# A change to a kernel

A Trainium2 kernel in Tile. Each change is traced through the code before it is run; then its result is given, and at the end why.

## The inputs

From the reference program:

~~~python
D_MODEL = 1024
BATCH = 1
SEQ = 1024
DEPTH = 1
DEC_BATCH = 8
DEC_SEQ = 1
PAST_LEN = 8192
PAGE_SIZE = 128
D_MIX = D_MODEL
D_GDN = D_MIX // 2
D_SGU = D_MIX - D_GDN
GDN_HEADS = 4
GDN_DK = D_GDN // GDN_HEADS
GDN_DV = D_GDN // GDN_HEADS
GDN_CHUNK = 64
CONV_W = 4
D_QKV = 3 * D_GDN
SGU_HEADS = 4
SGU_DH = D_SGU // SGU_HEADS
SGU_CHUNK = 128
D_FF = 4 * D_MODEL
D_PLE = 256
D_IN = D_QKV + D_GDN + 2 * GDN_HEADS + 2 * D_SGU
EPS = 1e-6
kernel_name = 'hybrid_gdn_chunkmlp_decode_step'
_first_inputs = setup_inputs
_narrow_inputs = setup_inputs
~~~

The reference program's inputs, by name, type and shape:

~~~text
x_prompt: float32 [1, 1024, 1024]
x_sample: float32 [8, 1, 1024]
state_conv: float32 [1, 8, 3, 1536]
state_gdn: float32 [1, 8, 4, 128, 128]
p_prompt: float32 [1, 1, 1024, 256]
p_sample: float32 [1, 8, 1, 256]
g_mix: float32 [1, 1024]
w_in: float32 [1, 1024, 3080]
w_conv: float32 [1, 4, 1536]
a_log: float32 [1, 4]
dt_bias: float32 [1, 4]
gdn_norm: float32 [1, 128]
sgu_ln_g: float32 [1, 512]
sgu_ln_b: float32 [1, 512]
w_s: float32 [1, 4, 128, 128]
b_s: float32 [1, 4, 128]
w_out: float32 [1, 1024, 1024]
g_ff: float32 [1, 1024]
w_up: float32 [1, 1024, 4096]
w_down: float32 [1, 4096, 1024]
g_ple: float32 [1, 1024]
w_ple: float32 [1, 256, 1024]
w_ple_gate: float32 [1, 1024, 1024]
g_final: float32 [1024]
~~~

## The kernel

This version passes the check below. Parts that the changes do not touch are left out, as marked.

~~~python
from contextlib import ExitStack
import concourse.bass as bass
import concourse.tile as tile
from concourse import mybir
from concourse._compat import with_exitstack
from concourse.masks import make_identity
F32 = mybir.dt.float32
F32R = mybir.dt.float32r
I32 = mybir.dt.int32
AF = mybir.ActivationFunctionType
ALU = mybir.AluOpType
AX = mybir.AxisListType
# ... lines 13 to 18 stand in the diff
D = 1024
KD = D // P
NH = 4
NU = T // P
DIN = 3080
DFF = 4096
DPLE = 256
EPS = 1e-6
PRI = 1000
# ... lines 28 to 37 stand in the diff
    tc: tile.TileContext,
    x_prompt,
    x_sample,
# ... lines 41 to 69 left out
):
    nc = tc.nc
    V, S, G, PE, SY = nc.vector, nc.scalar, nc.gpsimd, nc.tensor, nc.sync
    def pool(name, bufs=1, space=None):
        kw = {} if space is None else {"space": space}
        if space is not DRAM:
            kw["reuse_waits"] = "tile"
        return tc.tile_pool(name=name, bufs=bufs, **kw)
# ... lines 78 to 81 left out
    sr = ctx.enter_context(pool("sr"))
    sl = ctx.enter_context(pool("sl"))
    dram = ctx.enter_context(pool("dram", 1, DRAM))
    ident = cst.tile([P, P], F32, name="ident")
    make_identity(nc, ident)
    ones = cst.tile([P, P], F32, name="ones")
    G.memset(ones, 1.0)
    RA = [act.tile([P, NT], F32R, name=f"ra{i}") for i in range(16)]
# ... lines 90 to 98 left out
        S.activation(dst[0], src, AF.Copy, scale=gain)
        V.scalar_tensor_tensor(dst[1], in0=src, scalar=gain, in1=f32(dst[0]), op0=ALU.mult, op1=ALU.subtract)
    def load_w(src, hi_eng=S, lo_eng=V, prio=PRI):
        a, b = src.shape[1], src.shape[2]
        st = wst.tile([P, 1024], F32, tag="st", name="st")
        hi = wsp.tile([P, 1024], F32R, tag="whi", name="whi")
        lo = wsp.tile([P, 1024], F32R, tag="wlo", name="wlo")
        with tc.high_priority(prio):
            SY.dma_start(st.rearrange("p (a b) -> p a b", a=a), src)
            split(hi[:, :], lo[:, :], st[:, :], hi_eng, lo_eng)
        return hi.rearrange("p (a b) -> p a b", a=a), lo.rearrange("p (a b) -> p a b", a=a)
    gps = [None]
    def gemm_steps(whi, wlo, xs, evac, blocks=range(NB)):
        nk = len(whi)
        for n in blocks:
            o, w = BLK[n]
            ps = gps[0].tile([P, BW], F32, tag="g", name="g")
            for k in range(nk):
                xh, xl = xs[k][0][:, o : o + w], xs[k][1][:, o : o + w]
# ... lines 118 to 128 stand in the diff
    clock = [0.0]
    tasks = []
    def spawn(gen, delay=0.0):
        tasks.append([clock[0] + delay, gen])
    def wake():
        for t in list(tasks):
            while t in tasks and t[0] <= clock[0]:
# ... lines 136 to 147 left out
    def rsqrt(pl, out, a, tag):
        sh = list(a.shape)
        i = pl.tile(sh, I32, tag=tag + "i", name=tag + "i")
        t = pl.tile(sh, F32, tag=tag + "t", name=tag + "t")
        V.tensor_single_scalar(i, a.bitcast(I32), 1, ALU.logical_shift_right)
        V.tensor_scalar(i, i, -1, 0x5F3759DF, op0=ALU.mult, op1=ALU.add)
        r = i.bitcast(F32)
        for n in range(3):
            V.scalar_tensor_tensor(t, in0=r, scalar=-0.5, in1=a, op0=ALU.mult, op1=ALU.mult)
            V.tensor_mul(t, t, r)
            V.scalar_tensor_tensor(out if n == 2 else r, in0=t, scalar=1.5, in1=r, op0=ALU.add, op1=ALU.mult)
    xfm_d = dram.tile([KD, P, NT], F32, name="xfm_d")
    row_d = dram.tile([16, 1152], F32, name="row_d")
    gc_d = dram.tile([NH, T], F32, name="gc_d")
    rb_d = dram.tile([NH, T], F32, name="rb_d")
    inv_d = dram.tile([2, NH, 4, NU, 32, 32], F32, name="inv_d")
    ck_d = dram.tile([NH, NU, P, 5, P], F32, name="ck_d")
    us_d = dram.tile([32, P], F32, name="us_d")
    or_d = dram.tile([NH, P, T], F32, name="or_d")
    vs_d = dram.tile([NH, P, NT], F32, name="vs_d")
# ... lines 168 to 180 stand in the diff
            tg, nb = (("kt", 1), ("vt", 1), ("dt", 1), ("va", 1), ("at", 2), ("at", 2), ("sf", 2), ("sf", 2), ("kp", 1))[c]
            t = sr.tile([P, NT], F32, tag=tg, bufs=nb, name="xt")[:, :D]
            r = P if c < NU else TS
            SY.dma_start(t[:r], x_prompt[0, c * P : (c + 1) * P, :] if c < NU else x_sample[:, 0, :])
            xt.append((t, r, c))
# ... lines 186 to 191 left out
        units = [j * 512 + h * P for h in range(NH) for j in range(3)]
# ... lines 193 to 202 left out
        ps = prx.tile([P, 81], F32, tag="rB", bufs=1, name="vT")
# ... lines 204 to 208 left out
        triu = mc.tile([P, P], F32, name="triu")
        G.affine_select(triu, ones, pattern=[[1, P]], compare_op=ALU.is_ge, fill=0.0, base=0, channel_multiplier=-1)
        mneg = mc.tile([P, P], F32, name="mneg")
        V.tensor_scalar(mneg, triu, -1.0, 1e30, op0=ALU.add, op1=ALU.mult)
        nega = mc.tile([P, NH], F32, name="nega")
        SY.dma_start(nega, a_log[0].partition_broadcast(P))
        dtb = mc.tile([P, NH], F32, name="dtb")
# ... lines 216 to 221 stand in the diff
        for n, (o, w) in enumerate(BLK):
            c0, c1 = o // P, (o + w + P - 1) // P
            while len(xt) < min(c1 + 3, NU + 1):
                load_x(len(xt))
            for t, r, c in xt[c0:c1]:
                junk = pro.tile([P, D], F32, tag="junk", bufs=1, name="junk")
                S.activation(junk[:r], t[:r], AF.Square, accum_out=ssx[:r, c : c + 1])
            prio = tc.high_priority(2 * PRI)
            prio.__enter__()
            sc_ = slice(c0, c1)
# ... lines 232 to 241 left out
            for k in range(KD):
# ... lines 243 to 249 left out
                if k % 4 != 3:
                    S.copy(xf[:, :w], ps[:, :w])
                else:
                    V.tensor_copy(xf[:, :w], ps[:, :w])
                S.copy(RA[2 * k][:, o : o + w], xn[:, :w])
                (V if k % 4 == 1 else G).tensor_sub(RA[2 * k + 1][:, o : o + w], xn[:, :w], f32(RA[2 * k][:, o : o + w]))
                SY.dma_start(xfm_d[k, :, o : o + w], xf[:, :w])
        xs = [(RA[2 * k], RA[2 * k + 1]) for k in range(KD)]
        prx_cm.__exit__(None, None, None)
        pro_cm.__exit__(None, None, None)
# ... lines 260 to 265 stand in the diff
        gg = mc.tile([P, NH, 16], F32, name="gg")
        gc = mc.tile([P, 64], F32, name="gc")
        ngc = mc.tile([P, 32], F32, name="ngc")
        eg = mc.tile([P, 64], F32, name="eg")
        el = mc.tile([P, 32], F32, name="el")
# ... lines 271 to 276 stand in the diff
            S.copy(bgs.rearrange("p a b -> p (a b)"), zero)
            G.tensor_copy(bgs[:, :, 0:8], bgw)
            G.tensor_sub(bgs[:, :, 8:16], bgw, f32(bgs[:, :, 0:8]))
            bgt = sr.tile([16, NT], F32, tag="dt", name="bgt")
            for n, (o, w) in enumerate(BLK):
                ps = gps[0].tile([P, BW], F32, tag="g", name="g")
# ... lines 283 to 290 left out
        def gates(bgt):
# ... lines 292 to 322 left out
            PE.matmul(ps[:, 32:], lhsT=ones, rhs=gflat, start=True, stop=True)
            V.tensor_copy(gc, ps)
            V.tensor_scalar_mul(ngc, ps[:, :32], -1.0)
            S.activation(eg, gc, AF.Exp)
# ... lines 327 to 329 left out
            yield 0.6
            ps = pst("gcT", (32, P))
            PE.transpose(ps, gc[:, :32], ident)
# ... lines 333 to 338 stand in the diff
        tail = mc.tile([P, 12, 12], F32, name="tail")
        ainv = mc.tile([P, 1024], F32, name="ainv")
        xinv = mc.tile([P, 1024], F32, name="xinv")
        def gemm_units(*evacs):
            ws = []
            for _ in evacs:
                ws.append(wq[ui[0]])
# ... lines 346 to 353 left out
        def conv_in(j, h):
            pre = sl.tile([P, NT + 4], F32, tag="pre", bufs=2, name="pre")
            V.memset(pre[:, 0:3], 0.0)
            def evac(ps, n, o, w):
                S.copy(pre[:, 3 + o : 3 + o + w], ps[:, :w])
            return pre, evac
        def conv(j, h, pre, dst):
            m = j * NH + h
            S.activation(dst, pre[:, 0:T], AF.Copy, scale=cw[:, 0, m : m + 1])
            for t in range(1, 4):
# ... lines 364 to 370 stand in the diff
            conv(j, h, pre, dst)
        def transposes(src, u0, name, **kw):
            ps = pst(name, **kw)
            for a in range(4):
                PE.transpose(ps[:, a * P : (a + 1) * P], src[:, (u0 + a) * P : (u0 + a + 1) * P], ident)
# ... lines 376 to 433 stand in the diff
            with tc.high_priority(PRI):
                V.tensor_mul(at, at, dt)
            yield KK
            for u in range(0, NU, 2):
                ps = pst("kk")
                for a in range(2):
                    c = slice((u + a) * P, (u + a + 1) * P)
                    PE.matmul(ps[:, a * 256 : a * 256 + 256], lhsT=k[:, c], rhs=kq[:, :, c], start=True, stop=True)
                for a in range(2):
                    c = slice((u + a) * P, (u + a + 1) * P)
                    r = rk[:, u + a : u + a + 1]
                    V.scalar_tensor_tensor(at[:, c], in0=ps[:, a * 256 : a * 256 + P], scalar=r, in1=at[:, c],
                                           op0=ALU.mult, op1=ALU.mult)
# ... lines 447 to 454 stand in the diff
            for b in range(4):
                SY.dma_start(inv_d[0, h, b].rearrange("u s c -> s u c"),
                             at3[32 * b : 32 * b + 32, :, 32 * b : 32 * b + 32])
            SY.dma_start(ainv[hp, :], inv_d[0, h].rearrange("b u s c -> (b u) (s c)"))
            A = ainv[hp, :].rearrange("p (s c) -> p s c", c=32)
            X = xinv[hp, :].rearrange("p (i j) -> p i j", j=32)
            G.memset(xinv[hp, :], 0.0)
            G.memset(xinv[hp, :][:, 0:1024:33], 1.0)
            for j in range(31):
                m = 31 - j
                w = j + 1
                t = tn.tile([P, 256], F32, tag="it", bufs=2, name="it")
                tv = t[hp, : m * w].rearrange("p (i c) -> p i c", c=w)
                a = A[:, j, j + 1 :][:, :, None].to_broadcast([32, m, w])
                x = X[:, j : j + 1, :w].to_broadcast([32, m, w])
# ... lines 470 to 476 stand in the diff
            G.memset(sf, 0.0)
            G.memset(t64[0:64], 0.0)
            Q = [slice(32 * b, 32 * b + 32) for b in range(4)]
            td = [t64[Q[0], :, 0:32], t64[Q[1], :, 32:64], t64[Q[2], :, 0:32], t64[Q[3], :, 0:32]]
            for b in range(4):
                SY.dma_start(td[b], inv_d[1, h, b].rearrange("u i j -> i u j"))
            for b in range(4):
                V.transpose(sf3[Q[b], :, Q[b]], td[b])
# ... lines 485 to 579 stand in the diff
            V.tensor_mul(f, rq, rq)
            V.tensor_mul(oss, oss, f)
            V.tensor_scalar(oss, oss, 1.0 / P, EPS, op0=ALU.mult, op1=ALU.add)
            rsqrt(sm, f[:, :], oss[:, :], "ro")
            V.tensor_mul(f, f, rq)
            g["f"] = f
        def gdn_out(h):
            hi, lo = RA[8 + 2 * h], RA[9 + 2 * h]
            f = gs[h]["f"]
            for u0 in (0, 4, 8):
                w = 512 if u0 < 8 else TS
                cs = slice(u0 * P, u0 * P + w)
                z = tn.tile([P, 512], F32, tag="zt", bufs=2, name="zt")
                SY.dma_start(z[:, :w], zs_d[h, :, cs])
                if u0 < 8:
                    o = tn.tile([P, 512], F32, tag="sq", bufs=2, name="oh")
                    SY.dma_start(o, or_d[h, :, cs])
                    V.tensor_mul(v3(o), v3(o), f[:, u0 : u0 + 4, None].to_broadcast([P, 4, P]))
                    yield 4.0
                    ps = transposes(o, 0, "oT")
                else:
                    ps = og[:, h * TS : h * TS + TS]
                V.scalar_tensor_tensor(z[:, :w], in0=ps, scalar=gdnn, in1=z[:, :w], op0=ALU.mult, op1=ALU.mult)
# ... lines 603 to 618 stand in the diff
                conv(0, h, qp[0], kq[:, 1, :T])
                conv(1, h, kp[0], kq[:, 0, :T])
# ... lines 621 to 629 stand in the diff
                S.activation(t[:, o : o + w], ps[:, :w], func)
            yield from gemm_units(evac)
            SY.dma_start(dst, t)
# ... lines 633 to 643 stand in the diff
                    PE.transpose(ps[:11, b * P : b * P + P], tail[:, a * 4 + b, 0:11], ident)
                tr = sr.tile([11, 512], F32, tag="va", name="tr")
                V.tensor_copy(tr, ps[:11, :])
                SY.dma_start(conv_prompt[0, 0, :, a * 512 : a * 512 + 512], tr[0:3, :])
# ... lines 648 to 653 stand in the diff
                SY.dma_start(hist, state_conv[0, :, :, a * 512 : a * 512 + 512].rearrange("t j f -> (t j) f"))
                yield 3.0
                ps = pst("hT", (P, 96))
                for b in range(4):
                    m = a * 4 + b
                    PE.transpose(ps[:, b * 24 : b * 24 + 24], hist[:, b * P : (b + 1) * P], ident[:24, :24])
                V.tensor_copy(xx[:, a * 4 : a * 4 + 4, :, 0:3], ps.rearrange("p (m t j) -> p m t j", m=4, j=3))
            V.tensor_copy(xx[:, :, :, 3], tail[:, :, 3:11])
            sa = mc.tile([P, 3, NH, TS], F32, name="sa")
            sb = mc.tile([P, 3, NH, TS], F32, name="sb")
            saf = sa.rearrange("p j h t -> p (j h) t")
            sbf = sb.rearrange("p j h t -> p (j h) t")
            for j in range(4):
                wj = cw[:, j, :, None].to_broadcast([P, 12, TS])
                dst = saf if j == 0 else sbf
# ... lines 669 to 681 left out
            dq = mc.tile([P, 32], F32, name="dq")
            rsf = rs.rearrange("p a b -> p (a b)")
            V.tensor_scalar_add(rsf, ps[:, :64], 1e-6)
            rsqrt(mc, rsf, rsf, "rs")
# ... lines 686 to 688 left out
            V.tensor_mul(dq, dq, rs[:, 1, :])
            V.tensor_mul(kq_s[:, :, 0], sk_, rs[:, 1, :])
            V.tensor_mul(kq_s[:, :, 1], sq_, rs[:, 0, :])
# ... lines 692 to 698 stand in the diff
                    PE.matmul(ps[:, 2 * r : 2 * r + 2], lhsT=s0[:, t, :], rhs=kq_s[:, r, :], start=True, stop=True)
            btf = mc.tile([P, 32], F32, name="btf")
            V.tensor_copy(btf.rearrange("p (h t) -> p h t", h=NH), beta[:, :, NU:])
            so = mc.tile([P, 32, 2], F32, name="so")
            V.tensor_mul(so, ps.rearrange("p (r j) -> p r j", j=2), egf[:, :, None].to_broadcast([P, 32, 2]))
            su = mc.tile([P, 32], F32, name="su")
# ... lines 705 to 710 left out
            ps = pst("so", (P, 32))
            PE.matmul(ps, lhsT=ones, rhs=pr[:, 0, :], start=True, stop=True)
            V.tensor_scalar(rs[:, 0, :], ps, 1.0 / P, EPS, op0=ALU.mult, op1=ALU.add)
            rsqrt(mc, rs[:, 1, :], rs[:, 0, :], "rt")
            V.tensor_mul(og, og, rs[:, 1, :])
            yield 1.0
            ps = pst("uT", (32, P))
            PE.transpose(ps, su, ident)
            sur = mc.tile([32, P], F32, name="sur")
            V.tensor_copy(sur, ps)
# ... lines 721 to 743 stand in the diff
                vc = tn.tile([P, NH, P], F32, tag="sq", bufs=2, name="vc")
                SY.dma_start(vc[:, :, :r], vs_d[:, :, c * P : c * P + r].rearrange("j p c -> p j c"))
                yield 2.5
                for j in range(NH):
                    PE.transpose(ps[:r, j * P : j * P + P], vc[:, j, :r], ident)
                if c == NU:
                    vt = mc.tile([TS, 512], F32, name="vg8")
                else:
                    if c % 2 == 0:
                        vt2 = sr.tile([P, 2, 512], F32, tag=("kt", "vt", "dt", "va")[c // 2], name="vg")
                    vt = vt2[:, c % 2, :]
                st6 = sm.tile([P, 6], F32, tag="st6", name="st6")
                mv = sm.tile([P, 2], F32, tag="mv", name="mv")
                V.bn_stats(st6[:r], ps[:r])
                V.bn_aggr(mv[:r], st6[:r])
                rv = sm.tile([P, 1], F32, tag="rv", name="rv")
                V.tensor_scalar_add(mv[:r, 1:2], mv[:r, 1:2], EPS)
                rsqrt(sm, rv[:r], mv[:r, 1:2], "rl")
                V.tensor_scalar(vt[:r], ps[:r], mv[:r, 0:1], rv[:r], op0=ALU.subtract, op1=ALU.mult)
# ... lines 763 to 768 stand in the diff
                hs = slice(h * P, h * P + P)
                for c0 in (0, 4):
                    ps = pst("mx")
                    for a in range(4):
                        PE.matmul(ps[:, a * P : a * P + P], lhsT=vgs[c0 + a][:, hs], rhs=wsT[:, h, :], start=True, stop=True)
                    mt = tn.tile([P, 512], F32, tag="zt", bufs=2, name="mt")
                    V.tensor_add(v3(mt[:, :]), v3(ps[:, :]), bsb[:, h : h + 1, :].to_broadcast([P, 4, P]))
                    cs = slice(c0 * P, c0 * P + 512)
                    G.tensor_mul(us[h][:, cs], us[h][:, cs], mt)
                    yield 1.0
                ps = pst("ms", (P, TS))
                PE.matmul(ps, lhsT=vgs[NU][:TS, hs], rhs=i8[:, h, :], start=True, stop=True)
                V.scalar_tensor_tensor(us[h][:, T:NT], in0=ps, scalar=bsb[:, h, 0:1], in1=us[h][:, T:NT],
                                       op0=ALU.add, op1=ALU.mult)
        us = []
# ... lines 784 to 806 stand in the diff
                sv3 = load_s0(r4 // TS)
                G.tensor_mul(sv3, sv3, egf[:, r4 : r4 + 8, None].to_broadcast([P, 8, P]))
# ... lines 809 to 814 stand in the diff
            for _ in range(2):
                xk = sl.tile([P, 2, NT], F32, tag="kq", bufs=2, name="x1")
                X1 += [xk[:, 0, :], xk[:, 1, :]]
            X1 += [sl.tile([P, NT], F32, tag="fo", bufs=2, name="x1") for _ in range(2)]
            for m in range(KD):
                SY.dma_start(X1[m], xfm_d[m])
            RB = [sr.tile([P, NT], F32R, tag=t, bufs=b, name="rb")
                  for t, b in (("at", 2), ("at", 2), ("sf", 2), ("sf", 2), ("dt", 1), ("kp", 1), ("kt", 1), ("vt", 1))]
            XN = [(RA[2 * m], RA[2 * m + 1]) if m < 4 else (RB[2 * m - 8], RB[2 * m - 7]) for m in range(KD)]
            def out_half(half):
                xs = [(RA[8 * half + 2 * k], RA[8 * half + 2 * k + 1]) for k in range(4)]
                r0 = 512 * (1 - half)
                for m2 in range(4):
# ... lines 828 to 830 left out
                    for m in (2 * m2, 2 * m2 + 1):
                        c = slice((m % 2) * P, (m % 2) * P + P)
                        def evo(ps, n, o, w):
                            b = slice(o, o + w)
# ... lines 835 to 837 left out
                        yield from gemm_steps([whi[:, k, c] for k in range(4)], [wlo[:, k, c] for k in range(4)], xs, evo)
            def out_src(half, m):
                r0 = 512 * (1 - half)
# ... lines 841 to 850 stand in the diff
    wst2 = ctx.enter_context(pool("wst2"))
    gps[0] = ctx.enter_context(pool("psg2", 4, PSUM))
    pss = ctx.enter_context(pool("pss2", 4, PSUM))
# ... lines 854 to 866 left out
    def stage():
        n = len(staged)
        if n < len(plan):
            st = (wst if n % 2 else wst2).tile([P, 1024], F32, tag="st", name="st")
# ... lines 871 to 873 left out
    def halves():
        n = len(ready)
        if n < len(plan):
            hi = wsp.tile([P, 1024], F32R, tag="whi", name="whi")
            lo = wsp.tile([P, 1024], F32R, tag="wlo", name="wlo")
# ... lines 879 to 890 left out
    def unit(xs, evac, blocks=range(NB)):
# ... lines 892 to 901 left out
    def tok_stat(ss, power, chunks=range(NU + 1)):
        ps = pss.tile([P, 16], F32, tag="s2", name="ms")
# ... lines 904 to 914 left out
        else:
            rsqrt(tp, tok[:, :], tok[:, :], "rp")
        return tok
    def row_stat(ss, out, i, power):
        tok = tok_stat(ss, power)
        ps = pss.tile([P, P], F32, tag="s2", name="msT")
        PE.transpose(ps[:9, :], tok, ident)
        row = tp.tile([9, P], F32, tag="row", bufs=1, name="row")
# ... lines 923 to 934 stand in the diff
        for j in range(4):
            hi, lo = RA[8 + 2 * j], RA[9 + 2 * j]
            def evu(ps, n, o, w):
# ... lines 938 to 940 left out
                S.activation(hi[:, o : o + w], t[:, :w], AF.Square)
                V.tensor_mul(q[:, :w], t[:, :w], t[:, :w])
                V.tensor_sub(lo[:, o : o + w], q[:, :w], f32(hi[:, o : o + w]))
            unit(xs, evu)
            hs.append((hi, lo))
        for m2 in range(4):
            whi, wlo = next_w()
            for m in (2 * m2, 2 * m2 + 1):
                c = slice((m % 2) * P, (m % 2) * P + P)
                def evd(ps, n, o, w):
# ... lines 951 to 953 left out
                    (V if b == 7 else G).tensor_add(xv, xv, t[:, :w])
                    if b == 7:
# ... lines 956 to 961 stand in the diff
        SY.dma_start(st, w_ple[0, k * P : (k + 1) * P, :])
        split(wpl[k][0][:, :], wpl[k][1][:, :], st[:, :], S, V)
    pp = [(RA[8 + 2 * k], RA[9 + 2 * k]) for k in range(2)]
    for n, (o, w) in enumerate(BLK):
        pt = []
        for c in range(o // P, (o + w + P - 1) // P):
            t = tp.tile([P, DPLE], F32, tag="pt", bufs=4, name="pt")
            r = P if c < NU else TS
# ... lines 970 to 972 left out
            ps = pss.tile([P, 512], F32, tag="s2", name="pT")
# ... lines 974 to 981 left out
        ps = pss.tile([P, BW], F32, tag="s2", name="em")
# ... lines 983 to 995 left out
                ps = pss.tile([P, 512], F32, tag="s2", name="yT")
# ... lines 997 to 1003 left out
    for blocks in ((0, 1), (2,)):
        for m in range(KD):
            def evg(ps, n, o, w):
# ... lines 1007 to 1010 left out
                xv = X1[m][:, o : o + w]
                G.tensor_add(xv, xv, t[:, :w])
# ... lines 1013 to 1018 stand in the diff
    "dt_bias", "gdn_norm", "sgu_ln_g", "sgu_ln_b", "w_s", "b_s", "w_out", "g_ff", "w_up", "w_down", "g_ple", "w_ple",
    "w_ple_gate", "g_final",
]
_OUTS = [
    (1, T, D), (TS, 1, D), (1, 1, 3, 1536), (1, 1, NH, P, P), (1, TS, 3, 1536), (1, TS, NH, P, P), (1, TS, 1, 512),
]
def kernel(**inputs):
    import numpy as _np
    import concourse.bacc as _bacc
    import concourse.tile as _tile
    from concourse.bass_utils import run_bass_kernel_spmd as _run
    nc = _bacc.Bacc("TRN2", target_bir_lowering=False, num_devices=1)
    arrays, args = {}, []
    for name in _INS:
        a = _np.ascontiguousarray(inputs[name])
        arrays[f"in_{name}"] = a
# ... lines 1035 to 1041 stand in the diff
~~~

## The check

Each version is built for the chip and then run in the instruction-level simulator with its race detector on. The run must end, and the outputs must be finite and agree with the reference within bounds. A version can fail by a data race, a semaphore race, a deadlock, NaN or inf, wrong values, a read of memory that it has not written, or a refusal by the build. The simulator fills memory that was never written with NaN and refuses most reads of bytes that still belong to an earlier tile. Tile gives a tile its slot at its first write; tiles of one tag take their slots in the order in which the code first writes them, while other ready work may be reordered; a deadlock over slots is found when the kernel is built.

## Change 1, to the kernel above

~~~diff
--- before.py
+++ after.py
@@ -13,6 +13,7 @@
 PSUM = bass.MemoryType.PSUM
 DRAM = bass.MemoryType.DRAM
 P = 128
+mark = lambda *a: None
 T = 1024
 TS = 8
 NT = T + TS
@@ -28,10 +29,13 @@
 BLK = [(0, 384), (384, 384), (768, 264)]
 BW = 384
 NB = len(BLK)
-HOP = 1.1
-CONV = 12.0
+HOP = 0.9
+CONV = 9.0
 KK = 15.0
-RB_W = 5.0
+PP = 3
+MRG = 1.8
+INV = 49.0
+RB_W = 8.0
 @with_exitstack
 def trunk_step_kernel(
     ctx: ExitStack,
@@ -118,11 +122,10 @@
                 PE.matmul(ps[:, :w], lhsT=whi[k], rhs=xh, start=(k == 0), stop=False)
                 PE.matmul(ps[:, :w], lhsT=wlo[k], rhs=xh, start=False, stop=False)
                 PE.matmul(ps[:, :w], lhsT=whi[k], rhs=xl, start=False, stop=(k == nk - 1))
-                if k % 2 == 1:
-                    if k == nk - 1:
-                        with tc.high_priority(PRI):
-                            evac(ps, n, o, w)
-                    yield 6 * w * 0.000425
+                if k == nk - 1:
+                    with tc.high_priority(PRI):
+                        evac(ps, n, o, w)
+                yield 3 * w * 0.000425
     def gemm(whi, wlo, xs, evac, blocks=range(NB)):
         for _ in gemm_steps(whi, wlo, xs, evac, blocks):
             pass
@@ -168,13 +171,13 @@
     zs_d = dram.tile([NH, P, NT], F32, name="zs_d")
     with ExitStack() as mix:
         mc = mix.enter_context(pool("mc"))
-        gps[0] = mix.enter_context(pool("psg", 2, PSUM))
+        gps[0] = mix.enter_context(pool("psg", 6 - PP, PSUM))
         sm = mix.enter_context(pool("sm", 2))
-        def pst(name, shape=(P, 512), tag="pp", bufs=2):
+        def pst(name, shape=(P, 512), tag="pp", bufs=PP):
             return pss.tile(list(shape), F32, tag=tag, bufs=bufs, name=name)
         pro_cm = pool("pro")
         pro = pro_cm.__enter__()
-        prx_cm = pool("prx", 5, PSUM)
+        prx_cm = pool("prx", PP + 1, PSUM)
         prx = prx_cm.__enter__()
         xt = []
         def load_x(c):
@@ -216,6 +219,7 @@
         SY.dma_start(dtb, dt_bias[0].partition_broadcast(P))
         S.activation(nega, nega, AF.Exp)
         V.tensor_scalar_mul(nega, nega, -1.0)
+        mark(nc, 'x')
         ssx = pro.tile([P, 9], F32, name="ssx")
         V.memset(ssx, 1.0)
         rstd = pro.tile([P, 9], F32, name="rstd")
@@ -260,6 +264,7 @@
         tn = mix.enter_context(pool("tn", 3))
         pss = mix.enter_context(pool("pss", 1, PSUM))
         psc = mix.enter_context(pool("psc", 1, PSUM))
+        mark(nc, 'units')
         ui = [0]
         bgw = mc.tile([P, KD, 8], F32, name="bgw")
         beta = mc.tile([P, NH, 16], F32, name="beta")
@@ -271,6 +276,7 @@
         egs = mc.tile([P, NH, TS], F32, name="egs")
         SY.dma_start(bgw, w_in[0, :, 2048:2056].rearrange("(k p) m -> p k m", p=P), allow_slow_non_contiguous=True)
         def gate_inputs():
+            mark(nc, 'bg')
             bgs = sr.tile([P, KD, P], F32R, tag="kt", name="bgs")
             zero = sr.tile([P, KD * P], F32, tag="vt", name="zero")
             V.memset(zero, 0.0)
@@ -333,6 +339,7 @@
             gcr = mc.tile([32, P], F32, name="gcr")
             V.tensor_copy(gcr, ps)
             SY.dma_start(gc_d.rearrange("h (u c) -> (h u) c", c=P), gcr)
+            gated.append(1)
         def prefetch(i):
             if i < len(units):
                 wq.append(load_w(in_src(units[i]), prio=PRI))
@@ -364,7 +371,7 @@
                 V.scalar_tensor_tensor(dst, in0=pre[:, t : t + T], scalar=cw[:, t, m : m + 1], in1=dst,
                                        op0=ALU.mult, op1=ALU.add)
             S.activation(dst, dst, AF.Silu)
-            V.tensor_copy(tail[:, m, 0:11], pre[:, T : T + 11])
+            G.tensor_copy(tail[:, m, 0:11], pre[:, T : T + 11])
         def conv_unit(j, h, dst):
             pre, evac = conv_in(j, h)
             yield from gemm_units(evac)
@@ -376,58 +383,54 @@
             return ps
         def v3(ap):
             return ap.rearrange("p (u c) -> p u c", c=P)
-        def gdn_prep(h, kq, vf):
+        gs = {}
+        gated = []
+        scanned = []
+        def ck_put(h, j, t):
+            SY.dma_start(ck_d[h, :, :, j, :].rearrange("u p c -> p u c"), v3(t))
+        def gdn_gates(h, kq):
             q, k = kq[:, 1, :T], kq[:, 0, :T]
-            ktok = sr.tile([P, T], F32, tag="kt", name="ktok")
-            vtok = sr.tile([P, T], F32, tag="vt", name="vtok")
-            ss = sm.tile([P, 2, NU], F32, tag="ss", name="ss")
             hb = slice(h * NU, h * NU + NU)
-            bt = beta[:, h, :NU]
-            for u0 in (0, 4):
-                cs = slice(u0 * P, u0 * P + 512)
-                for j, src in ((0, k), (1, q)):
-                    ps = transposes(src, u0, "kT")
-                    sq = tn.tile([P, 512], F32, tag="sq", bufs=2, name="sq")
-                    S.activation(sq, ps, AF.Square)
-                    if j == 0:
-                        S.copy(ktok[:, cs], ps)
-                    V.tensor_reduce(ss[:, j, u0 : u0 + 4], v3(sq), axis=AX.X, op=ALU.add)
-                ps = transposes(vf, u0, "vT")
-                V.tensor_mul(v3(vtok[:, cs]), v3(ps), bt[:, u0 : u0 + 4, None].to_broadcast([P, 4, P]))
-                yield 1.5
-            SY.dma_start(ck_d[h, :, :, 0, :].rearrange("u p c -> p u c"), v3(vtok))
-            ssf = ss.rearrange("p a b -> p (a b)")
-            V.tensor_scalar_add(ssf, ssf, 1e-6)
-            rkq = sm.tile([P, 2, NU], F32, tag="rkq", bufs=4, name="rkq")
-            rsqrt(sm, rkq.rearrange("p a b -> p (a b)"), ssf, "rk")
-            rk = rkq[:, 0, :]
-            V.tensor_scalar_mul(rkq[:, 1, :], rkq[:, 1, :], P ** -0.5)
+            ck_put(h, 0, k)
+            dt = sr.tile([P, T], F32, tag="dt", name="dt")
+            SY.dma_start(dt, gc_d[h, :].partition_broadcast(P))
+            ps = pst("ss", (P, 16))
+            for j, src in ((0, k), (1, q)):
+                sq = []
+                for u0 in (0, 4):
+                    sq.append(tn.tile([P, 512], F32, tag="sq", bufs=2, name="sq"))
+                    S.activation(sq[-1], src[:, u0 * P : u0 * P + 512], AF.Square)
+                yield 1.0
+                for u in range(NU):
+                    PE.matmul(ps[:, j * NU + u : j * NU + u + 1], lhsT=sq[u // 4][:, u % 4 * P : u % 4 * P + P],
+                              rhs=ones[:, 0:1], start=True, stop=True)
+            ssf = sm.tile([P, 2 * NU], F32, tag="ss", name="ssf")
+            V.tensor_scalar_add(ssf, ps, 1e-6)
+            rkq = sm.tile([P, 2 * NU], F32, tag="rkq", bufs=4, name="rkq")
+            rsqrt(sm, rkq, ssf, "rk")
+            rk, rq = rkq[:, :NU], rkq[:, NU:]
+            V.tensor_scalar_mul(rq, rq, P ** -0.5)
             rkb = sm.tile([P, NU], F32, tag="rkb", name="rkb")
-            V.tensor_mul(rkb, rk, bt)
-            rke = sm.tile([P, NU], F32, tag="rke", name="rke")
-            V.tensor_mul(rke, rkb, eg[:, hb])
-            rkl = sm.tile([P, NU], F32, tag="rkl", name="rkl")
+            V.tensor_mul(rkb, rk, beta[:, h, :NU])
+            nrke = sm.tile([P, NU], F32, tag="nrke", bufs=4, name="nrke")
+            V.scalar_tensor_tensor(nrke, in0=rkb, scalar=-1.0, in1=eg[:, hb], op0=ALU.mult, op1=ALU.mult)
+            rkl = sm.tile([P, NU], F32, tag="rkl", bufs=4, name="rkl")
             V.tensor_mul(rkl, rk, el[:, hb])
+            gs[h] = dict(rq=rq, nrke=nrke, rkl=rkl)
             yield RB_W
             ps = pst("rbT", (NU, P))
             PE.transpose(ps, rkb, ident)
             rbr = sm.tile([NU, P], F32, tag="rbr", name="rbr")
             V.tensor_copy(rbr, ps)
             SY.dma_start(rb_d[h : h + 1, :].rearrange("o (u c) -> (o u) c", c=P), rbr)
-            kp = sr.tile([P, NT], F32, tag="kp", name="kp")
-            for t, r, j in ((kp[:, :T], rke, 1), (ktok[:, :], rkl, 3)):
-                V.tensor_mul(v3(t), v3(ktok[:, :]), r[:, :, None].to_broadcast([P, NU, P]))
-                SY.dma_start(ck_d[h, :, :, j, :].rearrange("u p c -> p u c"), v3(t))
             at = sr.tile([P, T], F32, tag="at", bufs=2, name="at")
             SY.dma_start(at, rb_d[h, :].partition_broadcast(P))
-            dt = sr.tile([P, T], F32, tag="dt", name="dt")
-            SY.dma_start(dt, gc_d[h, :].partition_broadcast(P))
-            qe = sr.tile([P, T], F32, tag="va", name="qe")
+            qe = sr.tile([P, NT], F32, tag="kp", name="qe")[:, :T]
             S.activation(qe, dt, AF.Exp)
             V.tensor_mul(qe, qe, q)
-            SY.dma_start(ck_d[h, :, :, 2, :].rearrange("u p c -> p u c"), v3(qe))
+            ck_put(h, 1, qe)
             with tc.high_priority(PRI):
-                G.tensor_add(v3(dt[:, :]), v3(dt[:, :]), mneg[:, None, :].to_broadcast([P, NU, P]))
+                V.tensor_add(v3(dt[:, :]), v3(dt[:, :]), mneg[:, None, :].to_broadcast([P, NU, P]))
             for u in range(NU):
                 c = slice(u * P, u * P + P)
                 S.activation(dt[:, c], dt[:, c], AF.Exp, bias=ngc[:, h * NU + u : h * NU + u + 1])
@@ -447,8 +450,25 @@
                     V.scalar_tensor_tensor(dt[:, c], in0=ps[:, a * 256 + P : a * 256 + 256], scalar=r, in1=dt[:, c],
                                            op0=ALU.mult, op1=ALU.mult)
                 yield 1.0
-            SY.dma_start(ck_d[h, :, :, 4, :].rearrange("u p c -> p u c"), v3(dt[:, :]))
-            return dict(at=at, rq=rkq[:, 1, :])
+            ck_put(h, 4, dt[:, :])
+            return at
+        def gdn_values(h, kq, vf):
+            ktok = sr.tile([P, T], F32, tag="kt", name="ktok")
+            vtok = sr.tile([P, T], F32, tag="vt", name="vtok")
+            for u0 in (0, 4):
+                for j, (src, dst) in enumerate(((kq[:, 0, :T], ktok), (vf, vtok))):
+                    ps = transposes(src, u0, "kT")
+                    for a in range(4):
+                        u = u0 + a
+                        c = slice(u * P, u * P + P)
+                        if j == 0:
+                            V.tensor_scalar_mul(dst[:, c], ps[:, a * P : a * P + P], gs[h]["rkl"][:, u : u + 1])
+                        else:
+                            S.mul(dst[:, c], ps[:, a * P : a * P + P], beta[:, h, u : u + 1])
+                    yield 1.0
+            ck_put(h, 2, ktok[:, :])
+            ck_put(h, 3, vtok[:, :])
+            gs[h]["values"] = True
         def gdn_inverse(h, at):
             hp = slice(32 * h, 32 * h + 32)
             at3 = v3(at)
@@ -470,7 +490,8 @@
                 G.tensor_mul(tv, a, x)
                 G.tensor_sub(X[:, j + 1 :, :w], X[:, j + 1 :, :w], tv)
             SY.dma_start(inv_d[1, h].rearrange("b u s c -> (b u) (s c)"), xinv[hp, :])
-            yield 42.0
+            yield INV
+            mark(nc, f'mrg{h}')
             sf = sr.tile([P, T], F32, tag="sf", bufs=2, name="sf")
             sf3 = v3(sf)
             t64 = sm.tile([P, NU, 64], F32, tag="t64", bufs=1, name="t64")
@@ -485,95 +506,82 @@
             xp = sm.tile([P, NU, 64], F32, tag="xp", bufs=1, name="xp")
             def j32(ap):
                 return ap.rearrange("p (u j) -> p u j", j=32)
-            ps = pst("m1", tag="pm", bufs=1)
+            ps = pst("m1")
             for a in (0, 2):
                 b = a + 1
                 for u in range(NU):
                     PE.matmul(ps[Q[b], u * 32 : u * 32 + 32], lhsT=at3[Q[a], u, Q[b]], rhs=td[a][:, u, :],
                               start=True, stop=True)
-                V.tensor_copy(xp[Q[b], :, :32], j32(ps[Q[b], : NU * 32]))
-            yield 1.1
-            ps = pst("m2", tag="pm", bufs=1)
+                S.copy(xp[Q[b], :, :32], j32(ps[Q[b], : NU * 32]))
+            yield MRG
+            ps = pst("m2")
             for a in (0, 2):
                 b = a + 1
                 for u in range(NU):
                     PE.matmul(ps[Q[a], u * 32 : u * 32 + 32], lhsT=xp[Q[b], u, :32], rhs=sf3[Q[b], u, Q[b]],
                               start=True, stop=True)
-                V.tensor_scalar_mul(sf3[Q[a], :, Q[b]], j32(ps[Q[a], : NU * 32]), -1.0)
-            yield 1.1
-            ps = pst("m3", tag="pm", bufs=1)
+                S.mul(sf3[Q[a], :, Q[b]], j32(ps[Q[a], : NU * 32]), -1.0)
+            yield MRG
+            ps = pst("m3")
             for u in range(NU):
                 PE.matmul(ps[Q[1], u * 32 : u * 32 + 32], lhsT=sf3[Q[1], u, Q[1]], rhs=xp[Q[1], u, :32],
                           start=True, stop=True)
-            V.tensor_scalar_mul(t64[Q[1], :, :32], j32(ps[Q[1], : NU * 32]), -1.0)
+            S.mul(t64[Q[1], :, :32], j32(ps[Q[1], : NU * 32]), -1.0)
             yield 0.9
             lo, hi = slice(0, 64), slice(64, 128)
-            ps = pst("m4", tag="pm", bufs=1)
+            ps = pst("m4")
             for u in range(NU):
                 PE.matmul(ps[hi, u * 64 : u * 64 + 64], lhsT=at3[lo, u, hi], rhs=t64[lo, u, :], start=True, stop=True)
             x2 = sm.tile([P, NU, 64], F32, tag="xp2", bufs=1, name="xp2")
-            V.tensor_copy(x2[hi], ps[hi, :].rearrange("p (u j) -> p u j", j=64))
-            yield 1.2
-            ps = pst("m5", tag="pm", bufs=1)
+            S.copy(x2[hi], ps[hi, :].rearrange("p (u j) -> p u j", j=64))
+            yield MRG
+            ps = pst("m5")
             for u in range(NU):
                 PE.matmul(ps[lo, u * 64 : u * 64 + 64], lhsT=x2[hi, u, :], rhs=sf3[hi, u, hi], start=True, stop=True)
-            V.tensor_scalar_mul(sf3[lo, :, hi], ps[lo, :].rearrange("p (u j) -> p u j", j=64), -1.0)
-            yield 1.2
+            S.mul(sf3[lo, :, hi], ps[lo, :].rearrange("p (u j) -> p u j", j=64), -1.0)
+            yield MRG
             return sf
         def gdn_scan(h, g, sf):
             st = None
             oss = sm.tile([P, NU], F32, tag="oss", bufs=4, name="oss")
-            cks = []
-            def uw_of(u):
+            for u in range(NU):
                 c = slice(u * P, u * P + P)
+                us = slice(u, u + 1)
                 ck = tn.tile([P, 5, P], F32, tag="ck", bufs=3, name="ck")
                 SY.dma_start(ck, ck_d[h, u])
-                ps = psc.tile([P, 2, P], F32, tag="uw", name="uw")
-                PE.matmul(ps[:, 0, :], lhsT=sf[:, c], rhs=ck[:, 0, :], start=True, stop=True)
+                k, qe, kl, vt, attn = (ck[:, j, :] for j in range(5))
+                ca = psc.tile([P, 2, P], F32, tag="ca", name="ca")
+                cb = psc.tile([P, 2, P], F32, tag="cb", name="cb")
                 if u:
-                    PE.matmul(ps[:, 1, :], lhsT=ck[:, 1, :], rhs=sf[:, c], start=True, stop=True)
-                uw = tn.tile([P, 2, P], F32, tag="uw", bufs=3, name="uw")
-                if u:
-                    S.copy(uw, ps)
-                else:
-                    S.copy(uw[:, 0, :], ps[:, 0, :])
-                cks.append((ck, uw))
-            uw_of(0)
-            yield 1.0
-            for u in range(NU):
-                c = slice(u * P, u * P + P)
-                ck, uw = cks[u]
-                qe, kl, attn = (ck[:, j, :] for j in (2, 3, 4))
-                ch = psc.tile([P, 2, P], F32, tag="ch", name="ch")
-                if u:
-                    PE.matmul(ch[:, 0, :], lhsT=uw[:, 1, :], rhs=st, start=True, stop=True)
-                    vn = tn.tile([P, P], F32, tag="vn", bufs=2, name="vn")
+                    PE.matmul(ca[:, 0, :], lhsT=k, rhs=st, start=True, stop=True)
+                    r = tn.tile([P, P], F32, tag="R", bufs=2, name="R")
                     with tc.high_priority(PRI):
-                        V.tensor_sub(vn, uw[:, 0, :], ch[:, 0, :])
+                        V.scalar_tensor_tensor(r, in0=ca[:, 0, :], scalar=g["nrke"][:, us], in1=vt, op0=ALU.mult, op1=ALU.add)
+                    vt = r[:, :]
                     yield HOP
-                else:
-                    vn = uw[:, 0, :]
-                cs = psc.tile([P, P], F32, tag="cs", name="cs")
-                PE.matmul(cs, lhsT=kl, rhs=vn, start=True, stop=True)
+                PE.matmul(cb[:, 0, :], lhsT=sf[:, c], rhs=vt, start=True, stop=True)
+                vn = tn.tile([P, P], F32, tag="vn", bufs=2, name="vn")
+                with tc.high_priority(PRI):
+                    S.copy(vn, cb[:, 0, :])
+                yield HOP
+                PE.matmul(ca[:, 1, :], lhsT=kl, rhs=vn, start=True, stop=True)
                 s2 = tn.tile([P, P], F32, tag="st", bufs=2, name="st")
                 with tc.high_priority(PRI):
                     if u:
                         V.scalar_tensor_tensor(s2, in0=st, scalar=eg[:, 32 + h * NU + u : 33 + h * NU + u],
-                                               in1=cs, op0=ALU.mult, op1=ALU.add)
+                                               in1=ca[:, 1, :], op0=ALU.mult, op1=ALU.add)
                     else:
-                        V.tensor_copy(s2, cs)
+                        V.tensor_copy(s2, ca[:, 1, :])
                 if u:
-                    PE.matmul(ch[:, 1, :], lhsT=qe, rhs=st, start=True, stop=False)
-                PE.matmul(ch[:, 1, :], lhsT=attn, rhs=vn, start=(u == 0), stop=True)
+                    PE.matmul(cb[:, 1, :], lhsT=qe, rhs=st, start=True, stop=False)
+                PE.matmul(cb[:, 1, :], lhsT=attn, rhs=vn, start=(u == 0), stop=True)
                 oc = tn.tile([P, P], F32, tag="oc", name="oc")
-                S.copy(oc, ch[:, 1, :])
+                S.copy(oc, cb[:, 1, :])
                 oq = tn.tile([P, P], F32, tag="oq", bufs=1, name="oq")
-                S.activation(oq, ch[:, 1, :], AF.Square, accum_out=oss[:, u : u + 1])
+                S.activation(oq, cb[:, 1, :], AF.Square, accum_out=oss[:, us])
                 SY.dma_start(or_d[h, :, c], oc)
                 st = s2
-                if u + 1 < NU:
-                    uw_of(u + 1)
-                    yield HOP
+                yield HOP
             SY.dma_start(gdn_prompt[0, 0, h], st)
             rq = g["rq"]
             f = sm.tile([P, NU], F32, tag="of", bufs=4, name="of")
@@ -603,16 +611,27 @@
                 split(hi[:, cs], lo[:, cs], z[:, :w], S, V)
                 if u0 < 8:
                     yield 1.5
-        gs = {}
-        def chain(h, kq, vf):
-            g = gs[h] = yield from gdn_prep(h, kq, vf)
+        def chain(h, kq):
+            mark(nc, f'prep{h}')
+            while not gated:
+                yield 0.5
+            at = yield from gdn_gates(h, kq)
+            mark(nc, f'inv{h}')
+            sf = yield from gdn_inverse(h, at)
+            while len(scanned) < h or "values" not in gs[h]:
+                yield 0.5
+            mark(nc, f'scan{h}')
+            yield from gdn_scan(h, gs[h], sf)
+            scanned.append(h)
+        def values(h, kq, vf):
+            while h not in gs:
+                yield 0.5
+            yield from gdn_values(h, kq, vf)
             if h == NH - 1:
                 spawn(sample(), 8.0)
-            sf = yield from gdn_inverse(h, g["at"])
-            yield from gdn_scan(h, g, sf)
         def head(h):
             kq = sl.tile([P, 2, NT], F32, tag="kq", bufs=2, name="kq")
-            vf = sr.tile([P, T], F32, tag="va", name="vf")
+            mark(nc, f'q{h}')
             if h == 0:
                 qp, kp = conv_in(0, h), conv_in(1, h)
                 yield from gemm_units(qp[1], kp[1])
@@ -621,9 +640,13 @@
                 yield from gate_inputs()
             else:
                 yield from conv_unit(0, h, kq[:, 1, :T])
+                mark(nc, f'k{h}')
                 yield from conv_unit(1, h, kq[:, 0, :T])
+            spawn(chain(h, kq), CONV)
+            mark(nc, f'v{h}')
+            vf = sr.tile([P, T], F32, tag="va", name="vf")
             yield from conv_unit(2, h, vf[:, :])
-            spawn(chain(h, kq, vf), CONV)
+            spawn(values(h, kq, vf), CONV)
         def spill_unit(func, dst):
             t = sl.tile([P, NT], F32, tag="fo", bufs=2, name="fo")
             def evac(ps, n, o, w):
@@ -633,11 +656,15 @@
         og = mc.tile([P, 32], F32, name="og")
         kq_s = mc.tile([P, 32, 2], F32, name="kq_s")
         egf = egs.rearrange("p h t -> p (h t)")
-        def load_s0(h):
-            t = sr.tile([P, TS, P], F32, tag=("kt", "vt")[h % 2], name="s0")
+        def load_s0(h, early=False):
+            if early:
+                t = sl.tile([P, NT + 4], F32, tag="pre", bufs=2, name="s0")[:, :T].rearrange("p (t v) -> p t v", t=TS)
+            else:
+                t = sr.tile([P, TS, P], F32, tag=("kt", "vt")[h % 2], name="s0")
             SY.dma_start(t, state_gdn[0, :, h].rearrange("t k v -> k t v"))
             return t
         def sample():
+            mark(nc, 'convout')
             for a in range(3):
                 ps = pst("tl")
                 for b in range(4):
@@ -648,6 +675,7 @@
                 SY.dma_start(conv_sample[0, :, 2, a * 512 : a * 512 + 512], tr[3:11, :])
                 yield 1.5
             SY.dma_start(conv_sample[0, :, 0:2, :], state_conv[0, :, 1:3, :])
+            mark(nc, 'sample')
             xx = mc.tile([P, 12, TS, 4], F32, name="xx")
             for a in range(3):
                 hist = sr.tile([24, 512], F32, tag="va", name="hist")
@@ -692,7 +720,7 @@
             yield 4.0
             ps = pst("sk", (P, 64))
             for h in range(NH):
-                s0 = load_s0(h)
+                s0 = load_s0(h, True)
                 yield 4.0
                 for t in range(TS):
                     r = h * TS + t
@@ -721,23 +749,11 @@
             SY.dma_start(us_d[:, :], sur)
         vgs = []
         def sgu():
-            gb = xinv.rearrange("p (a b) -> p a b", a=2)
+            mark(nc, 'sguc')
+            gb = sr.tile([P, NT], F32, tag="kp", name="gb")[:, :1024].rearrange("p (a b) -> p a b", a=2)
             SY.dma_start(gb[:, 0, :], sgu_ln_g[0].partition_broadcast(P))
             SY.dma_start(gb[:, 1, :], sgu_ln_b[0].partition_broadcast(P))
-            wsT = ainv[:, 0:512].rearrange("p (h t) -> p h t", h=NH)
-            w00 = mc.tile([TS, NH], F32, name="w00")
-            bsb = ainv[:, 512:1024].rearrange("p (h t) -> p h t", h=NH)
-            SY.dma_start(bsb, b_s[0].partition_broadcast(P))
-            SY.dma_start(w00, w_s[0, :, 0, 0:1].rearrange("h o -> (h o)").partition_broadcast(TS), allow_slow_non_contiguous=True)
-            wsn = sr.tile([P, NH, P], F32, tag="dt", name="wsn")
-            SY.dma_start(wsn, w_s[0].rearrange("h t s -> t h s"))
-            yield 3.0
-            ps = pst("wT")
-            for h in range(NH):
-                PE.transpose(ps[:, h * P : h * P + P], wsn[:, h, :], ident)
-            V.tensor_mul(wsT, ps.rearrange("p (h t) -> p h t", h=NH), triu[:, None, :].to_broadcast([P, NH, P]))
-            i8 = mc.tile([TS, NH, TS], F32, name="i8")
-            V.tensor_mul(i8, ident[:TS, None, :TS].to_broadcast([TS, NH, TS]), w00[:, :, None].to_broadcast([TS, NH, TS]))
+            mark(nc, 'sgu')
             for c in range(NU + 1):
                 r = P if c < NU else TS
                 ps = pst("sT")
@@ -763,6 +779,26 @@
                 G.tensor_mul(vt[:r], vt[:r], gb[:r, 0, :])
                 G.tensor_add(vt[:r], vt[:r], gb[:r, 1, :])
                 vgs.append(vt)
+            sgu_done.append(1)
+        sgu_done = []
+        def sgu_mix():
+            mark(nc, 'sgumix')
+            wsT = ainv[:, 0:512].rearrange("p (h t) -> p h t", h=NH)
+            w00 = mc.tile([TS, NH], F32, name="w00")
+            bsb = ainv[:, 512:1024].rearrange("p (h t) -> p h t", h=NH)
+            SY.dma_start(bsb, b_s[0].partition_broadcast(P))
+            SY.dma_start(w00, w_s[0, :, 0, 0:1].rearrange("h o -> (h o)").partition_broadcast(TS), allow_slow_non_contiguous=True)
+            wsn = sr.tile([P, NT], F32, tag="at", bufs=2, name="wsn")[:, :512].rearrange("p (h s) -> p h s", h=NH)
+            SY.dma_start(wsn, w_s[0].rearrange("h t s -> t h s"))
+            yield 3.0
+            ps = pst("wT")
+            for h in range(NH):
+                PE.transpose(ps[:, h * P : h * P + P], wsn[:, h, :], ident)
+            V.tensor_mul(wsT, ps.rearrange("p (h t) -> p h t", h=NH), triu[:, None, :].to_broadcast([P, NH, P]))
+            i8 = mc.tile([TS, NH, TS], F32, name="i8")
+            V.tensor_mul(i8, ident[:TS, None, :TS].to_broadcast([TS, NH, TS]), w00[:, :, None].to_broadcast([TS, NH, TS]))
+            while not sgu_done:
+                yield 1.0
             yield 8.0
             SY.dma_start(sgu_v_sample[0, :, 0, :], vgs[NU][:TS])
             for h in range(NH):
@@ -784,23 +820,28 @@
         def u_unit(j, t):
             def evu(ps, n, o, w):
                 S.activation(t[:, o : o + w], ps[:, :w], AF.Gelu_apprx_tanh)
+            mark(nc, f'us{j}')
             yield from gemm_units(evu)
         def in_projection():
             for h in range(NH):
                 yield from head(h)
             for j in range(NH):
+                mark(nc, f'vs{j}')
                 yield from spill_unit(AF.Gelu_apprx_tanh, vs_d[j])
+            spawn(sgu(), 3.0)
             for j in range(NH):
                 if j % 2 == 0:
                     uk = sl.tile([P, 2, NT], F32, tag="kq", bufs=2, name="uk")
                 us.append(uk[:, j % 2, :])
                 yield from u_unit(j, us[j])
-            spawn(sgu(), 4.0)
+            spawn(sgu_mix(), 4.0)
             for h in range(NH):
+                mark(nc, f'z{h}')
                 yield from spill_unit(AF.Silu, zs_d[h])
         with tc.manual_schedule(engines={mybir.EngineType.PE}):
             weave(in_projection())
             drain()
+            mark(nc, 'sampB')
             for r4 in range(0, 32, 8):
                 ub = sr.tile([P, 8, P], F32, tag="va", name="ub")
                 SY.dma_start(ub, us_d[r4 : r4 + 8, :].partition_broadcast(P))
@@ -809,6 +850,7 @@
                 G.tensor_mul(ub, ub, kq_s[:, r4 : r4 + 8, 0:1].to_broadcast([P, 8, P]))
                 G.tensor_add(sv3, sv3, ub)
                 SY.dma_start(gdn_sample[0, :, r4 // TS].rearrange("t k v -> k t v"), sv3)
+            mark(nc, 'oper')
             for h in range(NH):
                 split(RA[2 * h][:, :], RA[2 * h + 1][:, :], us[h], S, V)
             X1 = [sl.tile([P, NT], F32, tag="pre", bufs=2, name="x1") for _ in range(2)]
@@ -841,10 +883,12 @@
                 return w_out[0, r0 : r0 + 512, m * 256 : m * 256 + 256].rearrange("(k p) m -> p k m", p=P)
             out_plan = [out_src(half, m) for half in range(2) for m in range(4)]
             wq_out = [load_w(out_plan.pop(0))]
+            mark(nc, 'outp0')
             for h in range(NH):
                 spawn(gdn_out(h), 5.0 * h)
             weave(out_half(0))
             drain()
+            mark(nc, 'outp1')
             weave(out_half(1))
     x1p = ctx.enter_context(pool("x1p"))
     tp = ctx.enter_context(pool("tp", 3))
@@ -923,12 +967,14 @@
         V.tensor_copy(row, ps[:9, :])
         SY.dma_start(row_d[i : i + 1, :].rearrange("o (a b) -> (o a) b", a=9), row)
         SY.dma_start(out, row_d[i, :NT].partition_broadcast(P))
+    mark(nc, 'outp')
     ss = x1p.tile([P, NT], F32, name="ss")
     rr = x1p.tile([P, NT], F32, name="rr")
     for m in range(KD):
         for o, w in BLK:
             add_ss(m, slice(o, o + w))
     xs = XN
+    mark(nc, 'mlp')
     row_stat(ss, rr, 1, -1)
     for b in range(8):
         hs = []
@@ -956,6 +1002,7 @@
                         split_gain((xs[m][0][:, o : o + w], xs[m][1][:, o : o + w]), xv, gple[:, m : m + 1])
                         add_ss(m, slice(o, o + w))
                 gemm([whi[:, k, c] for k in range(4)], [wlo[:, k, c] for k in range(4)], hs, evd)
+    mark(nc, 'ple')
     wpl = [(x1p.tile([P, D], F32R, name=f"wpl_h{k}"), x1p.tile([P, D], F32R, name=f"wpl_l{k}")) for k in range(2)]
     for k in range(2):
         st = tp.tile([P, D], F32, tag="yo", bufs=2, name="st")
@@ -1013,6 +1060,7 @@
                 add_ss(m, slice(o, o + w))
                 S.activation(xv, xv, AF.Copy, scale=gfin[:, m : m + 1])
             unit(xs, evg, blocks)
+        mark(nc, f'fin{blocks[0]}')
         final(range(BLK[blocks[0]][0] // P, (sum(BLK[blocks[-1]]) + P - 1) // P))
 _INS = [
     "x_prompt", "x_sample", "state_conv", "state_gdn", "p_prompt", "p_sample", "g_mix", "w_in", "w_conv", "a_log",
@@ -1035,7 +1083,7 @@
         args.append(nc.dram_tensor(f"in_{name}", a.shape, mybir.dt.from_np(a.dtype), kind="ExternalInput").ap())
     for i, shape in enumerate(_OUTS):
         args.append(nc.dram_tensor(f"out_{i}", shape, F32, kind="ExternalOutput").ap())
-    with _tile.TileContext(nc, schedule_with_timeline_sim=True) as tc:
+    with _tile.TileContext(nc) as tc:
         trunk_step_kernel(tc, *args)
     r = _run(nc, [arrays], core_ids=[0])
     return tuple(r.results[0][f"out_{i}"] for i in range(len(_OUTS)))
~~~

### Trace

1. The diff, hunk by hunk.
 - Constants: `mark` is a no-op; HOP, CONV and RB_W change; PP, MRG and INV are new.
 - `gemm_steps` yields at every k.
 - PSUM: `psg` takes 6-PP = 3, `pst` takes PP = 3, `prx` takes PP+1 = 4.
 - `gated` flag; the `tail` copy moves to G.
 - `gdn_prep` splits into `gdn_gates` and `gdn_values`. `ck_d` columns are reassigned, and qe moves from tag "va" to "kp".
 - The inverse merge uses "pp" instead of "pm", with evacuation on S.
 - The scan uses `ca`/`cb` and new algebra.
 - `chain`/`values` tasks are linked by `gs`, `gated` and `scanned`.
 - Early `load_s0` uses tag "pre". `sgu` splits off `sgu_mix`, gb goes to "kp", wsn to "at".
 - `schedule_with_timeline_sim` is dropped.

2. PSUM banks. During the prologue: psg 3, prx 4, "rB" 1, total 8. Afterwards: psg 3, "pp" 3, `ca` 1, `cb` 1, total 8. Before, it was 2 + 2 + "pm" 1 + uw, ch, cs 3 = 8. The printed lines fit exactly.

3. `gemm_steps`. With nk = 8, the evacuation still comes at k = 7 only, after `stop=True`. An interleaved task writes other tiles, and live tiles have separate banks, so its `start=True` cannot clear the bits of `g`. One unit takes 8·3·1032·0.000425 = 10.5 on the clock.

4. Square sums. `lhsT=sq[...128 tokens]`, `rhs=ones[:, 0:1]` gives sum over features per token in column j·8+u. For j=0, u=0: column 0; j=0, u=7: column 7; j=1, u=7: column 15. All 16 are written before `V.tensor_scalar_add(ssf, ps, 1e-6)`. Each group is closed at once, so clearing bits over the bank harms nothing; the Trainium skill's PSUM page says only bits are cleared, not data. `sq` has 2 slots: j=1's tiles wait on matmuls already emitted. No cycle.

5. Do the new `ck_d` columns match the reads? Writes are 0 = k, 1 = qe, 2 = ktok·rkl, 3 = vtok·beta, 4 = dt. The scan unpacks `k, qe, kl, vt, attn`. They match. All five are emitted before the scan: 0, 1 and 4 in `gdn_gates`, 2 and 3 before `gs[h]["values"] = True`, which `chain` tests.

6. The algebra. `lhsT=k` [dk, tok] with `rhs=st` [dk, dv] gives k·S. Scaled by `nrke` = -rk·beta·eg and added to vt, this is beta·v - beta·rk·eg·kS. Then `lhsT=sf` applies the same inverse that formerly made u and w, so vn equals the old u - w·S. For u=0, `vt` goes in directly and st is absent. The update kl.T·vn plus decay, and the output qe.T·st + attn.T·vn, are unchanged. Equal values result.

7. Accumulation in `cb`. For u=3: `cb[:, 0]` starts and stops, then `cb[:, 1]` starts with qe and continues with attn; only plain code lies between these two, with no other `start=True` in that bank. For u=0, attn starts itself and the unwritten `ca[:, 0]` is not read. At u=7 the same holds. Two heads in one `ca`? `len(scanned) < h` holds head h until h scans are complete.

8. Operands. `G.tensor_copy(tail…, pre…)` touches SBUF only, columns 1024..1034 of 1036. S evacuates m1 to m5 in fp32 from PSUM, legal for that engine. The multiplier in `S.mul(dst, ps, beta[:, h, u:u+1])` is a [P,1] operand, and the skill's ScalarE page allows a per-partition scale. `rsqrt(sm, rkq, ssf, "rk")` calls bitcast on a tile, as `i.bitcast(F32)` does.

9. First reads. `gdn_gates(0)` reads `gc_d`, `eg`, `beta`; `gated.append(1)` follows the `gc_d` DMA and `chain` waits for it. `values` waits for `h in gs`, set after rkl is written. The lists are defined before `weave` runs. `gs[h]` still receives "f".

10. PE order is manual, so can "at" with 2 slots cycle? Let chain 0 start at 0. Its gates yield 1+1+8+15+4 = 29, INV brings 78, and m4, the last reader of at(0), comes at 78+1.8+1.8+0.9 = 82.5. Heads are 31.5 apart, so chain 2 starts at 63 and its KK matmuls, whose V evacuation needs at(2), come at 63+25 = 88. m4(0) is earlier on PE with about 5.6 in hand. Chain 3 against chain 1 has the same gap. A late `gated` would shrink the margin for chain 0; the spawn of `gates` and part of its body are left out. Whether CONV = 9 gives it time is not shown by the printed lines.

11. Other tags, clock from the end of `gate_inputs`.
 - "kq": kq(0)'s last KK is near 38, while kq(2) is first written after about 42. uk comes near 147, after KK(3) near 133.
 - "kp": qe(3) is done near 114 and gb comes near 150.
 - "dt" and "kt": the vg tiles come after 150, dt(3) ends near 133, ktok(3) near 118.
 - "va": sample's tr and hist are spent near 140, vg takes it near 165.
 - "sf": sf(2) is written near 150, scan 0 ends near 117.
 - "pre": s0 comes after all convolutions, two slots, each read by matmuls before the tile two later.

12. "pp" under sharing. `sk` holds one slot across 12 of clock, and two slots remain for tiles evacuated at once; formerly one remained. `ss` is held across 1.0 and released by V without any later PE work. No closed cycle appears.

13. `sgu_mix` overwrites `ainv` near 193, after inverse 3's reads of it were emitted near 133; these are tracked tiles. wsn takes "at" after m4(3) near 186. `vgs` is complete because of `while not sgu_done`. gb no longer uses `xinv`, and its two halves are both loaded before the G reads.

14. Dropping `schedule_with_timeline_sim` changes the order of ready work; tile dependencies still order each access. Nothing printed relies on its timing.

15. Forecast. No fault follows from the printed lines. The riskiest access is at(2) reusing at(0)'s slot under fixed PE order, closed by m4(0) coming before KK(2) in step 10's count. The residual risk lies in the omitted timing of `gates` and `weave`. A pass is expected.

Verdict before the run: it passes the check (chance of passing: 80 in 100).

### Result

The version passed the check.

## Why change 1 passed

A near version produced NaN or inf:

~~~text
NonfiniteError: vs_d_106 has 16384 nan elements, 25%
~~~

From that version to this one:

~~~diff
--- before.py
+++ after.py
@@ -630,5 +630,4 @@
             if h == NH - 1:
                 spawn(sample(), 8.0)
-                spawn(sgu(), 25.0)
         def head(h):
             kq = sl.tile([P, 2, NT], F32, tag="kq", bufs=2, name="kq")
@@ -830,4 +829,5 @@
                 mark(nc, f'vs{j}')
                 yield from spill_unit(AF.Gelu_apprx_tanh, vs_d[j])
+            spawn(sgu(), 3.0)
             for j in range(NH):
                 if j % 2 == 0:
~~~

The change moves the order of emission between separate tasks, and `sgu()` could most easily have broken there. It reads all four heads of `vs_d` in one DMA, `vs_d[:, :, c * P : c * P + r]`. Each head is written only at the end of its `spill_unit`, by `SY.dma_start(dst, t)`. Tile can order a read only behind a write emitted before it. In the passing version `spawn(sgu(), 3.0)` stands after the `vs_d[j]` loop, so all four writes come first, whatever the delay constants are.

The near version started `sgu()` by clock, with `spawn(sgu(), 25.0)` at the end of `values(3)`. Counted from the end of head 3's v unit, `values` starts at CONV = 9, yields four times and ends at 13, so `sgu()` starts at 38. The four `vs_d` units take about 10.5 each and end near 10.5, 21, 31.6 and 42.1. At 38, heads 0 to 2 are written and head 3 is not.

One chunk read covers 4·128·128 = 65536 elements, and one head is 16384, or 25%. That is the message's figure exactly. The missing head being `j = 3` comes from this count; the message names only `vs_d_106`. That the simulator fills memory that was never written with NaN is its rule, given in the check.

The trace in hindsight. No single step decided it: steps 2, 5 to 7 and 9 to 13 close the visible risks. Step 11 puts gb "near 150", behind the `vs_d` loop that ends near 147, but no step asks who writes `vs_d` before `sgu()` reads it, which is what the near version broke. Step 10's "about 5.6 in hand" is only loosely rounded: its printed figures give 88 - 82.5 = 5.5, and the unrounded unit of 10.526 gives about 5.7. Steps 10 and 15 rest on the left-out `gates` and `weave` lines, and "CONV = 9 gives it time" is a guess. The pass settles, for the check, the at(2) slot order, the "pp" sharing and the dropped timeline option; none of these is settled for the chip.

To carry over. When a change moves a spawned consumer task among interleaved generators, list each DRAM tile it reads and confirm that every write it needs is emitted before the task's read, by code position or by a flag that the task tests (as `chain` tests `gated`), and not only by clock constants.
